# A change to a kernel

A Trainium2 kernel in Tile. Each change is traced through the code before it is run; then its result is given, and at the end why.

## The inputs

From the reference program:

~~~python
D_MODEL = 1024
BATCH = 1
SEQ = 256
DEPTH = 2
HEAD_DIM = 64
A_Q_HEADS = 8
A_KV_HEADS = 2
A_GROUP = A_Q_HEADS // A_KV_HEADS
A_WINDOW = 128
A_BLOCK = 128
B_HEADS = 8
GRID_W = 64
NA_KH = 8
NA_KW = 16
RET_HEADS = 8
RET_DK = D_MODEL // RET_HEADS
RET_DV = 2 * D_MODEL // RET_HEADS
RET_CHUNK = 128
D_FF = 4 * D_MODEL
N_EVEN = (DEPTH + 1) // 2
N_ODD = DEPTH // 2
EVEN_SPLITS = (A_Q_HEADS * HEAD_DIM, A_KV_HEADS * HEAD_DIM, A_KV_HEADS * HEAD_DIM,
               B_HEADS * HEAD_DIM, B_HEADS * HEAD_DIM, B_HEADS * HEAD_DIM)
EVEN_IN = sum(EVEN_SPLITS)
EVEN_MIX = (A_Q_HEADS + B_HEADS) * HEAD_DIM
ODD_SPLITS = (RET_HEADS * RET_DK, RET_HEADS * RET_DK, RET_HEADS * RET_DV, RET_HEADS * RET_DV)
ODD_IN = sum(ODD_SPLITS)
ODD_MIX = RET_HEADS * RET_DV
RMS_EPS = 1e-6
GN_EPS = 1e-5
DEPTH_2 = 1
MOBA_HEADS = 8
MOBA_BLOCK = 256
MOBA_TOPK = 3
MOBA_Q_CHUNK = 8
DSA_HEADS = 8
DSA_TOPK = 256
DSA_Q_CHUNK = 16
IDX_HEADS = 8
IDX_DIM = 64
MEM_LEN = 256
X_HEADS = 4
def setup_inputs(seed=0):
    out = dict(first_inputs(seed))
    for name, value in second_inputs(seed + 1).items():
        if name != "x":
            out[name + "_2"] = value
    return out
def setup_inputs(seed=0):
    import zlib
    import numpy as np
    out = dict(_drawn_inputs(seed))
    spreads = {}
    factors = {'attn_norm_e': 5.679,
     'q_norm_a': 8.0,
     'k_norm_a': 8.0,
     'sink_a': 8.0,
     'q_norm_b': 8.0,
     'k_norm_b': 8.0,
     'rpb_b': 8.0,
     'ret_norm_o': 3.434,
     'ret_gn_o': 7.131,
     'mem_2': 3.498,
     'g_in_2': 8.0,
     'b_merge_2': 8.0,
     'g_mem_2': 8.0,
     'w_mem_kv_2': 3.345,
     'w_up_cross_2': 3.334}
    for name, (base, spread) in spreads.items():
        noise = np.random.default_rng([zlib.crc32(name.encode()), seed]).standard_normal(out[name].shape)
        drawn = base * np.exp(spread * noise) if base else spread * noise
        out[name] = __import__('jax').numpy.asarray(drawn.astype(out[name].dtype))
    for name, factor in factors.items():
        out[name] = (out[name] * factor).astype(out[name].dtype)
    return out
~~~

## The kernel

This version passes the check below. Parts that the changes do not touch are left out, as marked.

~~~python
from contextlib import ExitStack
import numpy as np
import concourse.bass as bass
import concourse.tile as tile
from concourse import mybir
F32 = mybir.dt.float32
F32R = mybir.dt.float32r
AF = mybir.ActivationFunctionType
ALU = mybir.AluOpType
AX = mybir.AxisListType
PSUM = bass.MemoryType.PSUM
P = 128
S = 256
D = 1024
NT = 2
RMS_EPS = 1e-6
GN_EPS = 1e-5
NEG = -1e30
PAD = 32
G_ATTN, G_MLP0, G_MLP1, G_RET, G_GN, G_IN, G_MEM = 0, 8, 16, 24, 32, 48, 56
# ... lines 21 to 28 stand in the diff
def halfway(pool, n, dt, **kw):
    return pool.tile([P, n + 32], dt, **kw)[:, 16:16 + n]
class Pools:
    def __init__(self, tc, ctx, name):
        self.lines = ctx.enter_context(tc.tile_pool(name=name, bufs=1))
        self.mid = ctx.enter_context(tc.tile_pool(name=name + "_h", bufs=1))
        self.rest = ctx.enter_context(tc.tile_pool(name=name + "_s", bufs=1))
    def tile(self, shape, dt, **kw):
        n = 4
        for d in shape[1:]:
            n *= d
        return (self.rest if n % 512 else self.lines).tile(shape, dt, **kw)
    def half(self, n, dt, **kw):
        return halfway(self.mid, n, dt, **kw)
class Task:
    def __init__(self, gen, seq, prio, cond):
        self.gen, self.seq, self.prio, self.cond = gen, seq, prio, cond
class Kernel:
    RAW, WB, LOOK = 4, 5, 3
# ... lines 48 to 55 stand in the diff
        self.smallp = ctx.enter_context(tc.tile_pool(name="small", bufs=1))
        self.smallp.tile([P, PAD], F32, name="pad")
        self.mainp = ctx.enter_context(tc.tile_pool(name="main", bufs=1))
        self.wp = ctx.enter_context(tc.tile_pool(name="wp", bufs=1))
        self.ps = ctx.enter_context(tc.tile_pool(name="ps", bufs=1, space=PSUM))
        self.now = 0.0
        self.free = {"T": 0.0, "A": 0.0, "V": 0.0, "P": 0.0, "D": 0.0}
        self.ready, self.used, self.touch = {}, {}, {}
        self.tasks, self.seq, self.cur = [], 0, None
        self.res = {}
        self.banks = [0.0] * 8
        self.ev = {}
        self.mpool = None
    def spawn(self, gen, delay=0.0, prio=1):
        self.seq += 1
        self.tasks.append(Task(gen, self.seq, prio, ("at", self.now + delay)))
    def fire(self, *keys, at=0.0):
        for k in keys:
            self.ev[k] = at
    def give(self, name, n=1):
        self.res[name] += n
# ... lines 77 to 99 left out
        self.cur = task
# ... lines 101 to 105 left out
        task.cond = y if isinstance(y, tuple) else ("at", self.now + y)
    def drive(self, gen):
        self.spawn(gen, prio=self.FILL)
        while self.tasks:
            ready, later = [], []
            for task in self.tasks:
# ... lines 112 to 117 left out
                prio = task.prio() if callable(task.prio) else task.prio
# ... lines 119 to 126 left out
    def _cols(ap):
        lo = hi = ap.offset % ap.ap[0][0]
        for step, n in ap.ap[1:]:
            lo, hi = lo + min(0, step * (n - 1)), hi + max(0, step * (n - 1))
        return ap.tensor.name, lo, hi
    def _mark(self, table, ap, t, eng):
        name, lo, hi = self._cols(ap)
        table[name] = [w for w in table.get(name, ()) if w[0] < lo or w[1] > hi] + [(lo, hi, t, eng)]
    def _last(self, table, ap, eng):
        name, lo, hi = self._cols(ap)
        t = 0.0
        for a, b, end, e in table.get(name, ()):
            if a <= hi and lo <= b:
                if e == eng:
                    lat = 0.0 if eng == "T" else 0.12
                else:
                    lat = self.LAT if eng == "T" else 0.2 if e == "T" else 0.13
                t = max(t, end + lat)
        return t
# ... lines 146 to 175 left out
    def act(self, out, in_, func, bias=None, scale=1.0, accum_out=None):
        kw = {}
        ins, outs = [in_], [out]
        if bias is not None:
            kw["bias"] = bias
            ins.append(bias)
        if accum_out is not None:
            kw["accum_out"] = accum_out
            outs.append(accum_out)
        if not isinstance(scale, float):
            ins.append(scale)
        cost = self._n(out) / 1200 + 0.093 * (len(ins) + len(outs) - 1) - (0.042 if in_.space == PSUM else 0.0)
        end = yield from self._op("A", cost, outs, ins)
        self.nc.scalar.activation(out, in_, func, scale=scale, **kw)
        return end
    def vtt(self, out, a, b, op):
        end = yield from self._op("V", self._n(out) / 960 + 0.07, [out], [a, b])
        self.nc.vector.tensor_tensor(out, a, b, op=op)
        return end
    def vts(self, out, a, s1, s2, op0, op1=None):
        ptr = [s for s in (s1, s2) if s is not None and not isinstance(s, float)]
        fast = 2 if out.space == a.space else 1
        end = yield from self._op("V", self._n(out) / (960 * fast) + 0.07 + 0.06 * len(ptr), [out], [a] + ptr)
        if op1 is None:
            self.nc.vector.tensor_scalar(out, a, s1, s2, op0)
        else:
            self.nc.vector.tensor_scalar(out, a, s1, s2, op0, op1)
        return end
    def vstt(self, out, a, s, b, op0, op1):
        ptr = [] if isinstance(s, float) else [s]
        end = yield from self._op("V", self._n(out) / 960 + 0.07 + 0.06 * len(ptr), [out], [a, b] + ptr)
        self.nc.vector.scalar_tensor_tensor(out, a, s, b, op0, op1)
        return end
    def vttr(self, out, a, b, scale, init, op0, op1, acc):
        ptr = [] if isinstance(init, float) else [init]
        end = yield from self._op("V", self._n(out) / 960 + 0.08 + 0.06 * len(ptr), [out, acc], [a, b] + ptr)
# ... lines 212 to 214 left out
        end = yield from self._op("V", self._n(out) / 960 + 0.07, [out], [a])
# ... lines 216 to 218 left out
        end = yield from self._op("V", self._n(a) / 960 + 0.07, [out], [a])
# ... lines 220 to 222 left out
        end = yield from self._op("V", self._n(out) * 0.0064 + 0.07, [out], [a])
        self.nc.vector.reciprocal(out, a)
        return end
    def ptt(self, out, a, b, op):
        end = yield from self._op("P", self._n(out) * 0.0021 + 0.1, [out], [a, b])
        self.nc.gpsimd.tensor_tensor(out, a, b, op=op)
        return end
    def rsqrt(self, out, in_, n):
        end = yield from self._op("P", 0.1 + 0.23 + 0.165 * n, [out], [in_])
        self.nc.gpsimd.tensor_tensor(out, in_, self.mhalf[:, :n], op=ALU.pow)
        return end
    def pdma(self, out, in_):
        self.nc.gpsimd.dma_start(out, in_)
        self.free["P"] = max(self.free["P"], self.now) + 1.04
    def mt(self, shape, name, dt=F32, bufs=1):
        n = 4
        for d in shape[1:]:
            n *= d
        pool = self.smallp if n % 2048 else self.mainp
        return pool.tile(shape, dt, name=name, tag=name, bufs=bufs)
    def bank(self):
        return self.ps.tile([P, 512], F32, name="bank", tag="bank", bufs=8)
# ... lines 245 to 249 left out
        self.touch[out.tensor.name] = (self.free["T"], "T")
    def mm(self, out, lhsT, rhs, start, stop, shared=False):
        self.nc.tensor.matmul(out, lhsT, rhs, start=start, stop=stop, skip_group_check=shared)
        n = out.shape[-1]
        self._pe((n if rhs.dtype == F32R else 4 * max(n, P)) / 2400.0 + self.MMC, out)
    def mm3(self, out, xh, xl, wh, wl, start, stop):
        self.mm(out, xh, wh, start, False)
        self.mm(out, xh, wl, False, False)
        self.mm(out, xl, wh, False, stop)
    def transpose(self, out, in_):
        self.nc.tensor.transpose(out, in_, self.ident)
        self._pe(0.107, out)
    def split(self, hi, lo, src, scale=None):
# ... lines 263 to 265 left out
        yield from self.act(hi, src, AF.Copy, scale=scale)
# ... lines 267 to 269 left out
        add = lambda name, n, w=512: seq.extend([(name, w)] * n)
# ... lines 271 to 304 left out
    def load(self, eng, out, in_):
        eng.dma_start(out, in_)
        n = out.shape[0] * self._n(out) * 4
        self.free["D"] += max(n / 360e3, 0.18)
        self._mark(self.ready, out, self.free["D"] + 1.7, "D")
    def w_dma(self, a=None, b=4):
        i = self.wdma
        if i >= len(self.wseq):
            return
        name, w = self.wseq[i]
        n = 4 * w
        src = self.aps[name][self.woff[i]:self.woff[i] + P * n].rearrange("(p f) -> p f", p=P)
        if i not in self.wraw:
            self.wraw[i] = self.wp.tile([P, 2048], F32, name="raw", tag="raw", bufs=self.RAW)
        raw = self.wraw[i]
        if i < 2:
            for k in range(a or 0, b):
                self.load(self.nc.sync, raw[:, k * w:(k + 1) * w], src[:, k * w:(k + 1) * w])
        else:
            self.nc.sync.dma_start(raw[:, :n], src)
            t0 = max(self.free["D"], self.rawfree[i - self.RAW] if i >= self.RAW else 0.0)
            self.free["D"] = t0 + P * n * 4 / 360e3
            self._mark(self.ready, raw, self.free["D"] + 2.2, "D")
        if b == 4:
            self.wdma += 1
# ... lines 330 to 339 left out
    def w_hi(self):
        for n in range(2 * len(self.wseq)):
# ... lines 342 to 346 left out
            raw = self.wraw[n // 2][:, (n % 2) * m:(n % 2 + 1) * m]
            hi = self.w_tile("hi", n)
# ... lines 349 to 352 left out
    def w_lo(self):
        for n in range(2 * len(self.wseq)):
# ... lines 355 to 357 left out
            raw = self.wraw[n // 2][:, (n % 2) * m:(n % 2 + 1) * m]
            hi = self.whi[n]
            lo = self.w_tile("lo", n)
# ... lines 361 to 368 left out
            if n % 2 == 1:
                del self.wraw[n // 2]
                self.rawfree.append(t)
                self.w_dma()
    def w_get(self, h, j, lo=True):
        if h > self.hcur:
            self.hcur, self.hstart = h, max(self.now, self.free["T"])
        yield ("ev", ("w", h, j) if lo else ("hi", h, min(j, len(self.w_parts(h)) - 1)))
        w = self.wseq[h // 2][1]
        js = slice(j * w, (j + 1) * w)
        parts = [v[:, js] for v in (self.whalf[h] if lo else (self.whi[h],))]
        yield ("op", "T", [], parts)
        return parts if lo else parts[0]
    def w_done(self, h):
        while len(self.wfree) <= h:
            del self.whalf[len(self.wfree)], self.whi[len(self.wfree)]
            self.wfree.append(self.free["T"])
    def panel(self, xT, key, task, tmajor=False):
        xh, xl = xT
        yield ("acq", "bank", 2, 1)
        out = [self.bank(), self.bank()]
        h0 = self.wcur
        self.wcur += 4
        w = self.wseq[h0 // 2][1]
# ... lines 393 to 418 stand in the diff
        out = [self.bank(), self.bank()]
        h0 = self.wcur
        self.wcur += 4
        for k0, n in ((0, 2), (2, 2), (4, 4)):
            for f in range(4):
                o = out[f // 2][:, f % 2 * S:(f % 2 + 1) * S]
                fs = slice(f * P, (f + 1) * P)
                for k in range(k0, k0 + n):
                    yield ("ev", (key, 0, k // 4), (key, 1, k // 4))
                    h = h0 + k // 2
                    wh, wl = yield from self.w_get(h, k % 2)
                    self.mm(o, wh[:, fs], xh[:, k, :], k == 0 and f % 2 == 0, False, True)
                    self.mm(o, wh[:, fs], xl[:, k, :], False, False, True)
                    self.mm(o, wl[:, fs], xh[:, k, :], False, k == 7, True)
                    if f == 3 and k % 2 == 1:
                        self.w_done(h)
                    if k == 7 and f % 2 == 1:
                        self.spawn(task(f // 2, out[f // 2]))
    def proj(self, xT, k0, nk, acc, first, last, key, task=None, cmajor=False):
        xh, xl = xT
        for kg in range(0, nk, 4):
            h0 = self.wcur
            self.wcur += 4
            order = [(c, t) for c in range(2) for t in range(NT)]
            end = last and kg + 4 == nk
            if end and not cmajor:
                order = [(c, t) for t in range(NT) for c in range(2)]
            for c, t in order:
                for j in range(4):
                    k = k0 + kg + j
                    yield ("ev", (key, t, k // 4))
                    h = h0 + c * 2 + j // 2
                    wh, wl = yield from self.w_get(h, j % 2)
                    tk = slice(t * P, (t + 1) * P)
                    kx = k % xh.shape[1]
                    self.mm3(acc[t][c], xh[:, kx, tk], xl[:, kx, tk], wh, wl, first and kg + j == 0,
                             last and kg + j == nk - 1)
                    if t == 1 and j % 2 == 1:
                        self.w_done(h)
                    if end and j == 3:
                        self.spawn(task(t, c, acc[t][c]))
    def boundary(self, scale, key, gcol, xT, st):
        def task(t, c, acc):
            if scale is not None:
                yield ("ev", ("r2", t))
            xs = self.x[t][:, c * 512:(c + 1) * 512]
            if scale is None:
                yield from self.vtt(xs, acc, xs, ALU.add)
            else:
                yield from self.vstt(xs, acc, scale[t], xs, ALU.mult, ALU.add)
# ... lines 469 to 475 stand in the diff
        yield ("acq", "nraw", 1)
        yield ("rdy", x[:, c * 512:(c + 1) * 512])
        yield ("acq", "bank", 1)
        ps = self.bank()
        yield ("op", "T", [], [x[:, c * 512:(c + 1) * 512]])
        for j in range(4):
            k = c * 4 + j
# ... lines 483 to 505 stand in the diff
            ms = self.mt([P, 1], f"ms{t}", bufs=2)
            yield from self.vts(ms, ss[t][:, 0:1], ss[t][:, 1:2], 1.0 / D, ALU.add, ALU.mult)
            yield from self.vts(ms, ms, RMS_EPS, None, ALU.add)
            yield from post(t, ms)
        return [ss[0], ss[1], [], [], fin]
    def xT_tiles(self):
        return [self.mt([P, 8, S], n, F32R) for n in ("xh", "xl")]
    def heads_T(self, src, dst, t, key, scale=1.0):
        n = src.shape[1] // P
        yield ("rdy", src)
        yield ("acq", "bank", 1)
        ps = self.bank()
        yield ("op", "T", [], [src])
        for i in range(n):
            self.transpose(ps[:, i * P:(i + 1) * P], src[:, i * P:(i + 1) * P])
        pv = ps[:, :n * P].rearrange("p (i q) -> p i q", i=n)
        end = yield from self.act(dst[:, :n, t * P:(t + 1) * P], pv, AF.Copy, scale=scale)
        self.done(ps)
        self.fire(key, at=end)
    def split_T(self, src, hi, lo, k0, t, key, scale=None):
        n = src.shape[1] // P
        yield ("rdy", src)
        yield ("acq", "bank", 1)
        ps = self.bank()
# ... lines 530 to 534 left out
        else:
            pv = ps[:, :n * P].rearrange("p (i q) -> p i q", i=n)
            hi, lo = (v[:, k0:k0 + n, t * P:(t + 1) * P] for v in (hi, lo))
        end = yield from self.split(hi, lo, pv, scale)
        self.done(ps)
        self.fire(key, at=end)
    def full_head(self, pool, q, kT, v, den, o, col, w, done):
        yield ("acq", "bank", 1)
        ps = self.bank()
# ... lines 544 to 555 left out
        ps = self.bank()
# ... lines 557 to 561 left out
        pT = pool.tile([P, 512], F32, name="pT", tag="pT", bufs=self.hb)
# ... lines 563 to 569 left out
    def even_head(self, pool, q, kT, v, o, j, tab, init, sink=None):
        yield ("acq", "bank", 1)
        ps = self.bank()
# ... lines 573 to 579 left out
        tb = yield from tab()
# ... lines 581 to 602 left out
        ps = self.bank()
# ... lines 604 to 624 left out
    def causal_head(self, pool, qT, kT, v, tabs, den, o, col, done):
        rng = [(0, P), (P, 3 * P)]
        yield ("acq", "bank", 1)
        ps = self.bank()
# ... lines 629 to 640 left out
        ps = self.bank()
# ... lines 642 to 644 left out
        pT = pool.tile([P, 512], F32, name="pT", tag="pT", bufs=self.hb)
# ... lines 646 to 652 left out
    def heads(self, name, n, wait, make, post):
# ... lines 654 to 656 left out
        self.res["hd" + name] = self.hb
        self.res["hn" + name] = 0
        def done():
            self.give("hd" + name)
            self.give("hn" + name)
        for i in range(n):
            yield ("acq", "hd" + name, 1)
            self.spawn(make(i, o, done))
        yield ("acq", "hn" + name, n)
        yield from post(o)
    def run(self):
        nc, aps = self.nc, self.aps
        self.plan()
        x = [self.mt([P, D], f"x{t}") for t in range(NT)]
        self.x = x
        const = self.mt([P, K_MAIN], "const")
        self.cols = self.mt([P, N_COLS], "cols")
# ... lines 674 to 690 stand in the diff
        nc.vector.memset(self.mhalf, -0.5)
        self.kx = self.mt([P, 4, S], "kx")
        self.vx = [self.mt([P, 512], f"vx{t}") for t in range(NT)]
        self.spawn(self.warm(), prio=20)
        self.spawn(self.w_hi())
        self.spawn(self.w_lo())
        self.drive(self.main())
    def warm(self):
        zero = self.vx[1][:, :P]
        self.nc.vector.memset(zero, 0.0)
        zero = zero.bitcast(mybir.dt.bfloat16)
        yield ("acq", "bank", 1)
        ps = self.bank()
# ... lines 704 to 709 stand in the diff
    def main(self):
        self.first()
        yield from self.even()
        yield from self.mlp(0)
        yield from self.odd()
        yield from self.mlp(1)
        yield from self.hybrid()
    def first(self):
        self.r, self.em = [None] * 2, [None] * 2
        def post(t, ms):
            self.r[t] = self.mt([P, 1], f"r{t}", bufs=2)
            yield from self.rsqrt(self.r[t], ms, 1)
            self.em[t] = self.mt([P, 1], f"em{t}")
            end = yield from self.vts(self.em[t], ms, RMS_EPS, None, ALU.mult)
            self.fire(("st", "e", t), at=end)
            return
# ... lines 726 to 762 stand in the diff
            qn = pool.tile([P, 512], F32, name="qn", tag="qn", bufs=2)
            yield from self.act(qn[:, :w], ps[:, :w], AF.Square)
            st = pool.tile([P, 8], F32, name="st", tag="st", bufs=2)
            yield from self.vreduce(st[:, :nh], qn[:, :w].rearrange("p (h d) -> p h d", d=64), ALU.add)
            yield from self.vts(st[:, :nh], st[:, :nh], 1.0 / 64, self.em[t], ALU.mult, ALU.add)
            yield from self.rsqrt(st[:, :nh], st[:, :nh], nh)
            yield from self.vtt(qn[:, :w].rearrange("p (h d) -> p h d", d=64), ps[:, :w].rearrange("p (h d) -> p h d", d=64),
                     vap(st[:, :nh], [[1, nh], [0, 64]]), ALU.mult)
            return qn[:, :w]
        def qk_task(key, nh, dst, scale, vdst=None):
            def task(t, ps):
                yield ("ev", ("st", "e", t))
                yield ("acq", "qn", 1)
                if vdst is not None:
                    yield from self.split(vap(vdst[t][0], [[P, 2], [1, 64]]), vap(vdst[t][1], [[P, 2], [1, 64]]),
                               vap(ps[:, P:], [[64, 2], [1, 64]]), self.r[t])
                qn = yield from qk_norm(ps, t, nh)
                self.done(ps)
                yield from self.heads_T(qn, dst, t, (key, t), scale)
                self.give("qn")
            return task
        def v_task(key, dst, r):
            def task(t, ps):
                yield ("ev", ("st", "m", t))
                end = yield from self.act(dst[t], ps, AF.Copy, scale=r[t])
                self.done(ps)
                self.fire((key, t), at=end)
            return task
        qTa = pool.tile([P, 4, S], F32, name="qTa", tag="qTa")
        kTa = pool.tile([P, 1, S], F32, name="kTa")
        va = [[pool.half(256, F32R, name=f"va{n}{t}") for n in "hl"] for t in range(NT)]
        def pads():
            for v, n in [(v, 1) for t in range(NT) for v in va[t]] + [(v, 4) for t in range(NT) for v in vb[t]]:
                yield from self.act(vap(v[:, 64:], [[192, n], [1, 64]]), vap(self.const[:, K_CM:], [[0, n], [1, 64]]), AF.Copy)
        self.spawn(pads(), 12.0, self.LOW)
        qTb = pool.tile([P, 4, S], F32, name="qTb", tag="qTb")
# ... lines 799 to 805 stand in the diff
            if i == 1:
                yield ("ev", *((("s", j) for j in range(8, 16))))
                if not oT[1]:
                    oT[1] += [pool.tile([P, 4, S], F32R, name="o", tag=n) for n in ("qTa", "qTb")]
            end = yield from self.split(oT[i][0][:, js, :], oT[i][1][:, js, :], o.rearrange("p (j q) -> p j q", j=2))
            self.done(o)
            self.fire(("o4", g), at=end)
            if ("o4", g ^ 1) in self.ev:
                self.fire(("oT", 0, i), ("oT", 1, i), at=end)
        def even_heads():
            self.res["hd"] = self.hb
            for j in range(16):
                if j == 0:
                    yield ("ev", ("qa", 0), ("qa", 1), ("ka", 0), ("ka", 1))
                if j == 8:
                    yield ("ev", "tb", *((n, t) for n in ("qb", "kb", "vb") for t in range(NT)))
                if j % 4 == 0:
                    yield ("acq", "bank", 1, 2)
                    o = self.bank()
                    self.spawn(out_group(j // 4, o))
                yield ("acq", "hd", 1)
                self.spawn(head_a(j, o) if j < 8 else head_b(j - 8, o))
        memT = [pool.tile([P, 8, S], F32R, name=n) for n in ("mh", "ml")]
        rm = [None] * 2
        def mem_post(t, ms):
            rm[t] = pool.tile([P, 1], F32, name=f"rm{t}")
            end = yield from self.rsqrt(rm[t], ms, 1)
            self.fire(("st", "m", t), at=end)
            return
# ... lines 835 to 859 stand in the diff
        self.spawn(even_heads())
        yield from self.panel(self.xT, "xe", qk_task("qb", 8, qTb, gg[:, 1:2]))
        yield from self.panel(self.xT, "xe", qk_task("kb", 8, kTb, 1.0))
        def head_b(h, o):
            rows = slice(64 * (h % 2), 64 * (h % 2) + 64)
            def tab():
                return tb[:, h]
                yield
            vc = slice(h // 2 * 192 + h % 2 * 64, h // 2 * 192 + h % 2 * 64 + P)
            return self.even_head(pool, lambda t: qTb[rows, h // 2, t * P:(t + 1) * P], kTb[rows, h // 2, :],
                                  lambda kt: (vb[kt][0][:, vc], vb[kt][1][:, vc]), o, 8 + h, tab, 3e38)
        def vb_task(t, ps):
            yield ("ev", ("st", "e", t))
            for e in range(2):
                hi, lo = (vap(v[:, e * P:], [[192, 4], [1, 64]]) for v in vb[t])
                end = yield from self.split(hi, lo, vap(ps[:, e * 64:], [[P, 4], [1, 64]]), self.r[t])
            self.done(ps)
            self.fire(("vb", t), at=end)
        yield from self.panel(self.xT, "xe", vb_task)
        def kx_task(t, ps):
            yield ("ev", ("st", "m", t))
# ... lines 881 to 895 left out
        self.r2 = [None] * 2
# ... lines 897 to 902 left out
        self.st = self.stats(post)
        self.xT = self.xT_tiles()
# ... lines 905 to 908 left out
    def _mlp(self, pool, i):
        key = f"m{i}"
# ... lines 911 to 914 left out
            def task(b, ps):
                yield ("acq", "h" + key, 1)
                h = pool.tile([P, 512], F32, name="h", tag="h", bufs=3)
                yield from self.act(h, ps, AF.Relu)
                self.done(ps)
                yield from self.vtt(h, h, h, ALU.mult)
                if j not in hTs:
                    hTs[j] = [pool.tile([P, 4, S], F32R, name=n, tag=n, bufs=2) for n in ("hh", "hl")]
                ks = slice(2 * b, 2 * b + 2)
                end = yield from self.split(hTs[j][0][:, ks, :], hTs[j][1][:, ks, :],
                                            h.rearrange("p (k q) -> p k q", k=2))
                self.fire((key + "h", b, j), at=end)
                self.give("h" + key)
# ... lines 928 to 931 left out
        for j in range(NG):
# ... lines 933 to 935 left out
            if j == NG - 1:
                r2 = self.r2
# ... lines 938 to 945 left out
    def mlp_out(self, hT, acc, first, last, task):
        hh, hl = hT
        h0 = self.wcur
        self.wcur += 4
        order = [(c, t) for c in range(2) for t in range(NT)]
        if last:
            order = [(c, t) for t in range(NT) for c in range(2)]
        for c, t in order:
            for j in range(4):
                h = h0 + c * 2 + j // 2
                wh, wl = yield from self.w_get(h, j % 2)
                tk = slice(t * P, (t + 1) * P)
# ... lines 958 to 977 left out
        self.st = self.stats(post)
        self.xT = self.xT_tiles()
# ... lines 980 to 982 left out
    def _odd(self, pool):
        nc, cols = self.nc, self.cols
        const = pool.tile([P, 768], F32, name="consto")
# ... lines 986 to 1010 left out
        KO = 2 * S + 16
        def qk_task(hp, qk):
            def task(t, ps):
                yield ("acq", "nat", 1)
                nat = pool.tile([P, 512], F32, name="nat", tag="nat", bufs=2)
                yield from self.act(nat, ps, AF.Copy)
                self.done(ps)
                yield from self.split_T(nat, *(vap(v[:, t * P:], [[KO, 2], [S, 2], [1, P]]) for v in qk), None, t,
                                        ("rqk", hp, t))
                self.give("nat")
            return task
        def v_task(hp, vv):
            def task(t, ps):
                yield ("ev", ("st", "o", t))
                end = yield from self.split(vv[t][0], vv[t][1], ps, vs[t])
                self.done(ps)
                self.fire(("rv", hp, t), at=end)
            return task
        def g_task(hp, sg):
            def task(t, ps):
                yield ("ev", ("st", "o", t))
                yield ("acq", "nat", 1)
                th = pool.tile([P, 512], F32, name="th", tag="nat", bufs=2)
                yield from self.act(th, ps, AF.Tanh, scale=hr[t])
                end = yield from self.vstt(sg[t], th, 1.0, ps, ALU.add, ALU.mult)
                self.done(ps)
                self.give("nat")
                self.fire(("rg", hp, t), at=end)
            return task
        def head(hp, hh, qk, vv, sg):
# ... lines 1041 to 1050 left out
            for jt in range(2):
                js = slice(KO + hh * S + jt * P, KO + hh * S + (jt + 1) * P)
                qs = slice(hh * S, (hh + 1) * S)
                self.mm3(ps[:, jt * S:(jt + 1) * S], qk[0][:, js], qk[1][:, js], qk[0][:, qs], qk[1][:, qs], True, True)
            at = pool.tile([P, 512], F32, name="at", tag="at", bufs=2)
# ... lines 1056 to 1132 left out
    def hybrid_input(self):
        const = self.const
# ... lines 1135 to 1145 left out
        self.st = self.stats(post)
        self.xT = self.xT_tiles()
# ... lines 1148 to 1150 left out
    def _hybrid(self, pool):
        nc, aps, const, x = self.nc, self.aps, self.const, self.x
# ... lines 1153 to 1157 left out
        def rope(ps, t, nh, rep=1):
# ... lines 1159 to 1176 left out
            def task(t, ps):
                yield ("ev", ("st", "h", t))
                yield ("acq", "ra", 1)
                a = yield from rope(ps, t, 8)
                self.done(ps)
                yield from self.heads_T(a, dst, t, (key, t), scale)
                self.give("ra")
            return task
        def v_task(key, dst):
            def task(t, ps):
                yield ("ev", ("st", "h", t))
                end = yield from self.act(dst[t], ps, AF.Copy, scale=r[t])
                self.done(ps)
                self.fire((key, t), at=end)
# ... lines 1191 to 1198 left out
            def task(t, ps):
                yield ("ev", ("st", "h", t))
                yield ("acq", "ra", 1)
                th = pool.tile([P, 512], F32, name="th", tag="ra", bufs=2)
                yield from self.act(th, ps, AF.Tanh, scale=hr[t])
                end = yield from self.vstt(sgs[key][t], th, 1.0, ps, ALU.add, ALU.mult)
                self.give("ra")
                self.done(ps)
                self.fire((key, t), at=end)
# ... lines 1208 to 1216 left out
                def task(t, ps, c=c, bc=bc):
                    yield ("ev", ("st", "h", t))
                    g = out[t][c]
                    yield from self.vstt(g, ps, r[t], bc, ALU.mult, ALU.add)
                    self.done(ps)
                    yield from self.act(g, g, AF.Tanh, scale=0.5)
                    self.fire(("mg", br, t, c))
# ... lines 1224 to 1259 left out
        def up(br, key, mg, last=False):
            yT = yTs[key]
            for c in range(2):
                yield ("acq", "bank", 2, 1)
                acc = [self.bank(), self.bank()]
                h0 = self.wcur
                self.wcur += 2
                for t in range(NT):
                    yield ("ev", (key + "y", t))
                    for j in range(4):
                        wh, wl = yield from self.w_get(h0 + j // 2, j % 2)
                        tk = slice(t * P, (t + 1) * P)
# ... lines 1272 to 1297 left out
        def index_task():
# ... lines 1299 to 1314 left out
            for t in range(NT):
                w = P * (t + 1)
                cur = sc[t]
                for rd in range(8):
# ... lines 1319 to 1324 left out
                    cur = nxt
# ... lines 1326 to 1340 left out
        def branch(key, tabs, wait):
# ... lines 1342 to 1349 left out
            self.spawn(self.heads(key, 8, [(key + n, t) for n in "qkv" for t in range(NT)] + wait, head,
# ... lines 1351 to 1380 left out
        def final(t, c, ps):
# ... lines 1382 to 1386 left out
            junk = self.mt([P, 512], "nraw", bufs=2)
# ... lines 1388 to 1399 left out
            for c2 in range(2):
# ... lines 1401 to 1403 left out
                else:
                    yield from self.act(ot, ot, AF.Copy, scale=rt)
                (nc.sync, nc.scalar)[c2].dma_start(aps["out"][t * P:(t + 1) * P, c2 * 512:(c2 + 1) * 512], ot)
            self.fire(("out", t))
        yield from self.proj(uT, 0, 8, acc, True, True, "u", final)
        yield ("ev", ("out", 0), ("out", 1))
def _pack(w, panels, kmajor=False):
# ... lines 1411 to 1415 left out
    for c, g in idx:
        a, b = panels[c]
        blk = w[g * 512:(g + 1) * 512, a:b].reshape(4, P, b - a).transpose(1, 0, 2)
        blocks.append(np.ascontiguousarray(blk).reshape(-1))
    return np.concatenate(blocks)
def _uniform(n, w=512):
    return [(i, i + w) for i in range(0, n, w)]
def _columns(v):
    return np.ascontiguousarray(np.asarray(v).reshape(-1, P).T)
def _constants():
# ... lines 1426 to 1438 stand in the diff
    inv = np.power(np.float32(10000.0), -np.arange(32, dtype=np.float32) * np.float32(2.0) / np.float32(64))
    for t in range(NT):
        ang = ((p + t * P).astype(np.float32) * inv[None, :].astype(np.float32)).astype(np.float64)
        co, si = np.cos(ang), np.sin(ang)
# ... lines 1443 to 1453 stand in the diff
                    (G_MEM, i["g_mem_2"][0])):
        t = _columns(v)
        cols[:, base:base + t.shape[1]] = t
    for base, n in ((C_QA, "q_norm_a"), (C_KA, "k_norm_a"), (C_QB, "q_norm_b"), (C_KB, "k_norm_b")):
        cols[:, base] = np.tile(i[n][0], 2)
    cols[:, C_SINK:C_SINK + 8] = i["sink_a"][0][None, :]
    cols[:, C_DEC:C_DEC + 8] = i["decay_fwd_o"][0][None, :]
# ... lines 1461 to 1470 stand in the diff
                        [(0, 512), (512, 768), (768, 1280), (1280, 1792), (1792, 2304)])
    wo = i["w_out_e"][0]
    oa = wo[:512].reshape(8, 64, D)[A_ORDER].reshape(512, D)
    f["w_out_e"] = _pack(np.concatenate([oa, wo[512:]], 0), _uniform(D), kmajor=True)
    w = i["w_in_o"][0]
    parts = []
    for hp in range(4):
        parts += [w[:, hp * 256:(hp + 1) * 256], w[:, D + hp * 256:D + (hp + 1) * 256],
                  w[:, 2 * D + hp * 512:2 * D + (hp + 1) * 512], w[:, 4 * D + hp * 512:4 * D + (hp + 1) * 512]]
    f["w_in_o"] = _pack(np.concatenate(parts, 1), _uniform(6 * D))
    f["w_out_o"] = _pack(i["w_out_o"][0], _uniform(D), kmajor=True)
    for l in range(2):
        f[f"w_mlp_in{l}"] = _pack(i["w_mlp_in"][l], _uniform(4 * D))
        f[f"w_mlp_out{l}"] = _pack(i["w_mlp_out"][l], _uniform(D), kmajor=True)
    f["w_mem"] = _pack(i["w_mem_kv_2"][0], _uniform(D))
# ... lines 1486 to 1497 left out
def build(nc, arrays, taps=()):
    aps = {n: nc.dram_tensor("in_" + n, a.shape, F32, kind="ExternalInput").ap() for n, a in arrays.items()}
    aps["out"] = nc.dram_tensor("out_0", (S, D), F32, kind="ExternalOutput").ap()
# ... lines 1501 to 1512 left out
~~~

## The check

Each version is built for the chip and then run in the instruction-level simulator with its race detector on. The run must end, and the outputs must be finite and agree with the reference within bounds. A version can fail by a data race, a semaphore race, a deadlock, NaN or inf, wrong values, a read of memory that it has not written, or a refusal by the build. The simulator fills memory that was never written with NaN and refuses most reads of bytes that still belong to an earlier tile. Tile gives a tile its slot at its first write; tiles of one tag take their slots in the order in which the code first writes them, while other ready work may be reordered; a deadlock over slots is found when the kernel is built.

## Change 1, to the kernel above

~~~diff
--- before.py
+++ after.py
@@ -21,8 +21,7 @@
 C_QA, C_KA, C_QB, C_KB, C_SINK, C_DEC = 64, 65, 66, 67, 68, 76
 N_COLS = 92
 K_ID, K_CM, K_CC, K_SS, K_MAIN = 0, 128, 384, 512, 640
-K_DIST, K_WM, K_EVEN = 640, 1024, 1088
-K_DPOS, K_DNEG, N_CONST = 1088, 1472, 1856
+K_DPOS, K_DNEG, N_CONST = 640, 1024, 1408
 A_ORDER = [0, 4, 1, 5, 2, 6, 3, 7]
 def vap(ap, dims):
     return bass.AP(ap.tensor, ap.offset, [ap.ap[0]] + [list(d) for d in dims])
@@ -48,8 +47,7 @@
     URG, LAT, MMC = 3.5, 0.3, 0.0035
     HB, EB = 3, 4
     MEM, BIAS = 14.0, 30.0
-    SC = (3,)
-    DMA0, X1, FINE, XP = 1.5, 2, 4, 8
+    DMA0, FINE = 1.5, 4
     FILL, LOW, IDLE = 9, 5, 7
     def __init__(self, ctx, tc, aps, taps=None):
         self.tc, self.nc, self.aps, self.ctx = tc, tc.nc, aps, ctx
@@ -393,26 +391,40 @@
         order = [(t, k) for k0, n in ((0, 2), (2, 2), (4, 4)) for t in range(NT) for k in range(k0, k0 + n)]
         if tmajor:
             order = [(t, k) for t in range(NT) for k in range(8)]
-        order = [(t, k, 3) for t, k in order]
-        if h0 == 0:
-            order = [(t, k, n) for t in range(NT) for k0 in (0, 4) for n in (1, 2) for k in range(k0, k0 + 4)]
-        for t, k, n in order:
+        for t, k in order:
             yield ("ev", (key, t, k // 4))
             h = h0 + k // 2
             o, tk = out[t][:, :w], slice(t * P, (t + 1) * P)
-            if n == 1:
-                wh = yield from self.w_get(h, k % 2, False)
-                self.mm(o, xh[:, k, tk], wh, k == 0, False)
-                continue
             wh, wl = yield from self.w_get(h, k % 2)
-            if n == 3:
-                self.mm(o, xh[:, k, tk], wh, k == 0, False)
-            self.mm(o, xh[:, k, tk], wl, False, False)
-            self.mm(o, xl[:, k, tk], wh, False, k == 7)
+            self.mm3(o, xh[:, k, tk], xl[:, k, tk], wh, wl, k == 0, k == 7)
             if t == 1 and k % 2 == 1:
                 self.w_done(h)
             if k == 7:
                 self.spawn(task(t, out[t]))
+    def first_panel(self, xT, key, task):
+        xh, xl = xT
+        yield ("acq", "bank", 2, 1)
+        out = [self.bank(), self.bank()]
+        self.wcur += 4
+        for step in range(9):
+            if step < 8:
+                k = step
+                yield ("ev", (key + "h", k))
+                wh = yield from self.w_get(k // 2, k % 2, False)
+                for t in range(NT):
+                    self.mm(out[t], xh[:, k, t * P:(t + 1) * P], wh, k == 0, False)
+            if step > 0:
+                k = step - 1
+                yield ("ev", (key + "l", k))
+                wh, wl = yield from self.w_get(k // 2, k % 2)
+                for t in range(NT):
+                    tk = slice(t * P, (t + 1) * P)
+                    self.mm(out[t], xh[:, k, tk], wl, False, False)
+                    self.mm(out[t], xl[:, k, tk], wh, False, k == 7)
+                    if k == 7:
+                        self.spawn(task(t, out[t]))
+                if k % 2 == 1:
+                    self.w_done(k // 2)
     def panel_T(self, xT, key, task):
         xh, xl = xT
         yield ("acq", "bank", 2, 1)
@@ -469,7 +481,25 @@
             self.done(acc)
             yield from self.norm_half(self.x[t], t, c, key, gcol, xT, st)
         return task
-    def norm_half(self, x, t, c, key, gcol, xT, st, scalar=False):
+    def gain_split(self, src, k, key, gcol, xT):
+        hi, lo = (v[:, k, :] for v in xT)
+        g = self.cols[:, gcol + k:gcol + k + 1]
+        end = yield from self.act(hi, src, AF.Copy, scale=g)
+        self.fire((key + "h", k), at=end)
+        end = yield from self.vstt(lo, src, g, hi.bitcast(F32), ALU.mult, ALU.subtract)
+        self.fire((key + "l", k), at=end)
+        if k % 4 == 3:
+            self.fire((key, 0, k // 4), (key, 1, k // 4), at=end)
+    def square_half(self, x, t, c, st, junk):
+        yield from self.act(junk, x[:, c * 512:(c + 1) * 512], AF.Square, accum_out=st[t][:, c:c + 1])
+        self.give("nraw")
+        st[2 + t].append(c)
+        if len(st[2 + t]) == 2:
+            yield from st[4](t)
+    def squares(self, x, t, c, st):
+        yield ("acq", "nraw", 1)
+        yield from self.square_half(x, t, c, st, self.mt([P, 512], "nraw", bufs=2))
+    def norm_half(self, x, t, c, key, gcol, xT, st):
         xh, xl = xT
         ks = slice(c * 4, c * 4 + 4)
         tk = slice(t * P, (t + 1) * P)
@@ -483,23 +513,13 @@
             self.transpose(ps[:, j * P:(j + 1) * P], x[:, k * P:(k + 1) * P])
         raw = self.mt([P, 512], "nraw", bufs=2)
         g = self.cols[:, gcol + c * 4:gcol + c * 4 + 4]
-        if scalar:
-            for k in range(4):
-                js = slice(k * P, (k + 1) * P)
-                yield from self.act(raw[:, js], ps[:, js], AF.Copy, scale=g[:, k:k + 1])
-        else:
-            yield from self.vtt(raw.rearrange("p (k q) -> p k q", k=4), ps.rearrange("p (k q) -> p k q", k=4),
-                                vap(g, [[1, 4], [0, P]]), ALU.mult)
+        yield from self.vtt(raw.rearrange("p (k q) -> p k q", k=4), ps.rearrange("p (k q) -> p k q", k=4),
+                            vap(g, [[1, 4], [0, P]]), ALU.mult)
         self.done(ps)
         end = yield from self.split(xh[:, ks, tk], xl[:, ks, tk], raw.rearrange("p (k q) -> p k q", k=4))
         self.fire((key, t, c), at=end)
         self.cur.prio = self.LOW
-        junk = raw
-        yield from self.act(junk, x[:, c * 512:(c + 1) * 512], AF.Square, accum_out=st[t][:, c:c + 1])
-        self.give("nraw")
-        st[2 + t].append(c)
-        if len(st[2 + t]) == 2:
-            yield from st[4](t)
+        yield from self.square_half(x, t, c, st, raw)
     def stats(self, post):
         ss = [self.mt([P, 2], f"ss{t}", bufs=2) for t in range(NT)]
         def fin(t):
@@ -674,17 +694,21 @@
         self.ident = const[:, K_ID:K_ID + P]
         self.const = const
         self.res["nraw"] = 2
+        self.evctx = ExitStack()
+        self.evpool = Pools(self.tc, self.evctx, "ev")
+        xT = self.evpool.tile([P, 8, 384], F32, name="tb", tag="tb").rearrange("p h k -> p (h k)")[:, :8 * S]
+        self.xTraw = xT = xT.rearrange("p (k q) -> p k q", k=8)
         self.free["D"] = self.DMA0
-        self.load(nc.scalar, self.ident, aps["const"][:, :P])
-        self.load(nc.sync, x[0][:, :512], aps["x"][0:P, :512])
+        self.load(nc.scalar, xT[:, 0:2], aps["xT"][:, 0:2])
+        self.w_dma(0, 2)
         self.load(nc.scalar, self.cols, aps["cols"])
-        self.load(nc.sync, x[0][:, 512:], aps["x"][0:P, 512:])
-        self.w_dma()
-        self.w_dma(0, self.X1)
-        self.load(nc.sync, x[1][:, :512], aps["x"][P:2 * P, :512])
-        self.load(nc.sync, x[1][:, 512:], aps["x"][P:2 * P, 512:])
-        self.w_dma(self.X1, 4)
-        self.load(nc.sync, const[:, P:], aps["const"][:, P:K_MAIN])
+        self.load(nc.sync, xT[:, 2:4], aps["xT"][:, 2:4])
+        self.w_dma(2, 4)
+        self.load(nc.sync, xT[:, 4:8], aps["xT"][:, 4:8])
+        self.w_dma(0, 4)
+        for t in range(NT):
+            self.load(nc.sync, x[t], aps["x"][t * P:(t + 1) * P, :])
+        self.load(nc.sync, const, aps["const"][:, :K_MAIN])
         for _ in range(self.RAW - 2):
             self.w_dma()
         self.mhalf = self.mt([P, 16], "mhalf")
@@ -704,6 +728,8 @@
         yield 1.4
         while self.hcur < 3:
             yield ("op", "T", [], [])
+            if self.hcur == 3:
+                break
             self.nc.tensor.matmul(ps[:, :256], zero[:, :P], zero[:, :256], start=True, stop=True)
             self._pe(0.213 if self.now < 7 else 0.11, ps)
         self.done(ps)
@@ -726,37 +752,28 @@
             yield
         st = self.stats(post)
         self.xT = self.xT_tiles()
+        for k in range(8):
+            self.spawn(self.gain_split(self.xTraw[:, k, :], k, "xe", G_ATTN, self.xT))
         for t in range(NT):
             for c in range(2):
-                self.spawn(self.norm_half(self.x[t], t, c, "xe", G_ATTN, self.xT, st, 2 * t + c in self.SC),
-                           prio=(1, self.XP)[t])
+                self.spawn(self.squares(self.x[t], t, c, st), prio=self.LOW)
     def even(self):
-        with ExitStack() as ctx:
-            yield from self._even(Pools(self.tc, ctx, "ev"))
+        with self.evctx:
+            yield from self._even(self.evpool)
     def _even(self, pool):
         nc, aps, cols = self.nc, self.aps, self.cols
         self.res["qn"] = 2
         self.hb = self.EB
-        const = pool.tile([P, K_EVEN - K_MAIN], F32, name="conste")
-        nc.sync.dma_start(const, aps["const"][:, K_MAIN:K_EVEN])
-        dist, wmask = const[:, K_DIST - K_MAIN:K_DIST - K_MAIN + 384], const[:, K_WM - K_MAIN:K_WM - K_MAIN + 64]
         gg = pool.tile([P, 2], F32, name="gg")
         for i, (cq, ck) in enumerate(((C_QA, C_KA), (C_QB, C_KB))):
             yield from self.vstt(gg[:, i:i + 1], cols[:, cq:cq + 1], 0.125, cols[:, ck:ck + 1], ALU.mult, ALU.mult)
         nsink = pool.tile([P, 8], F32, name="nsink")
         yield from self.vts(nsink, cols[:, C_SINK:C_SINK + 8], -1.0, None, ALU.mult)
-        tb = pool.tile([P, 8, 6 * 64], F32, name="tb")
+        tb = pool.tile([P, 8, 384], F32, name="tb", tag="tb")
         def bias_tables():
-            rp = aps["rpb"]
-            for r2 in range(2):
-                src = bass.AP(rp.tensor, rp.offset + r2 * 48 * 64 * P + 63, [[P - 1, 64], [64 * P, 48], [1, 64]])
-                self.pdma(tb[r2 * 64:(r2 + 1) * 64].rearrange("p h (j k) -> p (h j) k", k=64), src)
-            yield 15.0
-            wm = vap(wmask, [[0, 12], [1, 64]])
-            for h in range(0, 8, 2):
-                tv = tb[:, h:h + 2].rearrange("p h (j k) -> p (h j) k", k=64)
-                yield from self.ptt(tv, tv, wm, ALU.add)
-            self.fire("tb", at=self._last(self.ready, tb, "T"))
+            self.pdma(tb.rearrange("p h k -> p (h k)"), aps["rpb"])
+            yield 8.0
+            self.fire("tb", at=self.now)
         self.spawn(bias_tables(), self.BIAS, self.LOW)
         def qk_norm(ps, t, nh):
             w = nh * 64
@@ -799,7 +816,15 @@
         kTb = pool.tile([P, 4, S], F32, name="kTb")
         vb = [[pool.half(768, F32R, name=f"vb{n}{t}") for n in "hl"] for t in range(NT)]
         oT = [[pool.tile([P, 4, S], F32R, name=f"o{n}0") for n in "hl"], []]
-        self.res["pT"], self.res["tab"] = 2, 2
+        self.res["pT"], self.res["tab"] = 2, 3
+        tabs = {}
+        def distances():
+            for j in range(8):
+                yield ("acq", "tab", 1)
+                tabs[j] = pool.tile([P, 384], F32, name="tab", tag="tab", bufs=3)
+                self.pdma(tabs[j], aps["dist"][A_ORDER[j]])
+                self.fire(("tab", j), at=self.now + 3.0)
+        self.spawn(distances(), 12.0, self.LOW)
         def out_group(g, o):
             yield ("ev", *((("pv", j) for j in range(4 * g, 4 * g + 4))))
             i, js = g // 2, slice(2 * (g % 2), 2 * (g % 2) + 2)
@@ -835,25 +860,29 @@
             yield
         def mem_task():
             st = self.stats(mem_post)
-            for t in range(NT):
+            def fetch(src):
                 mem = pool.tile([P, D], F32, name="mem", tag="mem", bufs=1)
-                nc.sync.dma_start(mem, aps["mem"][t * P:(t + 1) * P, :])
+                nc.sync.dma_start(mem, src)
                 self.free["D"] = max(self.free["D"], self.now) + 1.5
                 self._mark(self.ready, mem, self.free["D"] + 2.2, "D")
+                return mem
+            for t in range(NT):
+                mem = fetch(aps["mem"][t * P:(t + 1) * P, :])
                 for c in range(2):
-                    self.cur.prio = self.LOW
-                    yield from self.norm_half(mem, t, c, "xm", G_MEM, memT, st)
+                    yield from self.squares(mem, t, c, st)
+            for c in range(2):
+                mem = fetch(aps["memT"][:, c * D:(c + 1) * D]).rearrange("p (k q) -> p k q", k=4)
+                for k in range(4):
+                    yield from self.gain_split(mem[:, k, :], c * 4 + k, "xm", G_MEM, memT)
         self.spawn(mem_task(), self.MEM, self.LOW)
-        yield from self.panel(self.xT, "xe", qk_task("qa", 8, qTa, gg[:, 0:1]), tmajor=True)
+        yield from self.first_panel(self.xT, "xe", qk_task("qa", 8, qTa, gg[:, 0:1]))
         yield from self.panel(self.xT, "xe", qk_task("ka", 2, kTa, 1.0, va))
         def head_a(j, o):
             h, n = A_ORDER[j], j % 2
             rows, vc = slice(64 * n, 64 * n + 64), slice(64 * n, 64 * n + P)
             def tab():
-                yield ("acq", "tab", 1)
-                tile_ = pool.tile([P, 384], F32, name="tab", tag="tab", bufs=2)
-                yield from self.vts(tile_, dist, -(2.0 ** -(h + 1)), None, ALU.mult)
-                return tile_
+                yield ("ev", ("tab", j))
+                return tabs.pop(j)
             return self.even_head(pool, lambda t: qTa[rows, j // 2, t * P:(t + 1) * P], kTa[rows, 0, :],
                                   lambda kt: (va[kt][0][:, vc], va[kt][1][:, vc]), o, j, tab,
                                   nsink[:, h:h + 1], cols[:, C_SINK + h:C_SINK + h + 1])
@@ -1426,13 +1455,7 @@
     c = np.zeros((P, N_CONST), np.float32)
     p = np.arange(P)[:, None]
     c[:, K_ID:K_ID + P] = np.eye(P)
-    d = np.abs(np.arange(384)[None, :] - P - p)
-    c[:, K_DIST:K_DIST + 384] = np.where(d <= 128, d, 1e30)
     c[:, K_CM + P:K_CM + 2 * P] = np.where(np.arange(P)[None, :] <= p, 0.0, NEG)
-    qc = p % 64
-    st = np.clip(qc - 8, 0, 48)
-    kc = np.arange(64)[None, :]
-    c[:, K_WM:K_WM + 64] = np.where((kc >= st) & (kc < st + 16), 0.0, NEG)
     diff = np.arange(384)[None, :] - P - p
     c[:, K_DPOS:K_DPOS + 384] = np.maximum(diff, 0)
     c[:, K_DNEG:K_DNEG + 384] = np.maximum(-diff, 0)
@@ -1443,11 +1466,22 @@
         c[:, K_CC + t * 64:K_CC + (t + 1) * 64] = np.concatenate([co, co], 1)
         c[:, K_SS + t * 64:K_SS + (t + 1) * 64] = np.concatenate([-si, si], 1)
     return c
+def _bias(rpb):
+    r2, qc = np.arange(P)[:, None, None] // 64, np.arange(P)[:, None, None] % 64
+    row, kc = np.arange(6)[None, :, None], np.arange(64)[None, None, :]
+    first = np.clip(qc - 8, 0, 48)
+    inside = (kc >= first) & (kc < first + 16)
+    vals = rpb[:, 5 - r2 + row, np.clip(kc - qc + 15, 0, 30)].transpose(1, 0, 2, 3)
+    return np.where(inside[:, None], vals, np.float32(NEG)).reshape(P, 8 * 384)
 def _layout(inputs):
     i = {k: np.asarray(v) for k, v in inputs.items()}
     f = {}
     f["x"] = i["x"][0]
     f["mem"] = i["mem_2"][0]
+    f["xT"] = f["x"].T.reshape(8, P, S).transpose(1, 0, 2)
+    f["memT"] = f["mem"].T.reshape(8, P, S).transpose(1, 0, 2).reshape(P, 8 * S)
+    d = np.abs(np.arange(384)[None, :] - P - np.arange(P)[:, None])
+    f["dist"] = np.where(d <= 128, d, 1e30)[None] * -(2.0 ** -(np.arange(8)[:, None, None] + 1.0))
     cols = np.zeros((P, N_COLS), np.float32)
     for base, v in ((G_ATTN, i["attn_norm_e"][0]), (G_MLP0, i["mlp_norm"][0]), (G_MLP1, i["mlp_norm"][1]),
                     (G_RET, i["ret_norm_o"][0]), (G_GN, i["ret_gn_o"][0]), (G_IN, i["g_in_2"][0]),
@@ -1461,10 +1495,7 @@
     cols[:, C_DEC + 8:C_DEC + 16] = i["decay_bwd_o"][0][None, :]
     f["cols"] = cols
     f["const"] = _constants()
-    rpb = np.zeros((2, 8, 6, P), np.float32)
-    for r2 in range(2):
-        rpb[r2, :, :, 48:79] = i["rpb_b"][0][:, 5 - r2:11 - r2, :]
-    f["rpb"] = np.tile(rpb, 64)
+    f["rpb"] = _bias(i["rpb_b"][0])
     w = i["w_in_e"][0]
     qa = w[:, :512].reshape(D, 8, 64)[:, A_ORDER].reshape(D, 512)
     f["w_in_e"] = _pack(np.concatenate([qa, w[:, 512:]], 1),
~~~

### Trace

1. Hunks in order.
   - Constants: K_DIST, K_WM and K_EVEN go; K_DPOS is 640, N_CONST 1408. SC, X1, XP go.
   - `panel` loses its h0 == 0 path; `first_panel` is new (two PSUM banks, weight halves 0 to 3).
   - `gain_split`, `square_half`, `squares` are new; `norm_half` loses `scalar`.
   - `run`: the "ev" pools open early, a tile of tag "tb" holds transposed x, and loads are reordered.
   - `warm` gains a break. `first` spawns eight `gain_split` and four `squares`.
   - `_even`: conste goes, tb is filled by one DMA, and tag "tab" has three buffers filled by `distances`. `mem_task` fetches four tiles of tag "mem".
   - Host: `_bias`, xT, memT, dist.

2. Shapes of transposed x. The tile is 8*384 = 3072 elements; the first 2048 are viewed as k=8, q=256. `f["x"].T.reshape(8, P, S).transpose(1, 0, 2)` gives (128, 8, 256) with [p, k, q] = x[q, 128k+p]. The loads cover 0:2, 2:4 and 4:8, hence all eight planes. Elements 2048 to 3071 are unwritten, but no line reads them under this tile. The read is clean.

3. Does the second tile of tag "tb" get the slot safely? Its first write is `self.pdma(tb.rearrange(...), aps["rpb"])`, after BIAS = 30. The earlier tile's readers are the two instructions of each `gain_split`, which need only three DMAs and cols. They are spawned before `even` starts, at prio 1 against LOW for the bias task. The write therefore waits for instructions coded earlier, none of which depends on tb. Both tiles have one shape. No cycle.

4. Legality in `gain_split`. `act(hi, src, AF.Copy, scale=g)` reads a [128,256] SBUF plane and a [128,1] pointer scale; the removed scalar branch used the same form. `vstt(lo, src, g, hi.bitcast(F32), mult, subtract)` has two SBUF inputs and a pointer scalar, all from partition 0, so the Trainium skill's quadrant hazard for VectorE does not arise. It gives lo = src*g - hi. hi is written by the ACT instruction just before, and Tile orders that cross-engine read. Both outputs are F32R for the matmul.

5. `first_panel` by hand. Step 0: event ("xeh",0), `w_get(0,0,False)`, two matmuls with start=True, one per bank. Step 1: hi of k=1 (half 0, j=1), then ("xel",0) and both lo products of k=0. Step 2: hi of k=2 (half 1), lo of k=1, then `w_done(0)`. Step 8: lo of k=7, stop on the xl product, spawn for t, then `w_done(3)`. Each bank has one start, as its first matmul, so its has_written bits are cleared once, as the skill's PSUM page asks. The 24 products per t match `mm3` over eight k. Half 1's hi is needed before half 0 is done; LOOK = 3 suggests room, but `w_hi` is left out. The replaced path also took hi of k=0..3 (halves 0 and 1) before any lo, so the hi half needed ahead is no deeper.

6. Could a later panel read planes not yet written? `self.fire((key, 0, k // 4), (key, 1, k // 4))` fires when k%4 is 3, though the eight tasks are separate, so k=3 might end before k=2. `first_panel` waits on every h and l event before returning, and the "ka" panel follows it with `yield from`. For memory the eight splits run in sequence inside `mem_task`, so k=3 implies 0 to 2. Closed.

7. Weight loads. `w_dma(0, 2)` loads quarters 0 and 1 of raw 0 without advancing; `w_dma(2, 4)` loads 2 and 3 and advances; `w_dma(0, 4)` loads all of raw 1; RAW-2 = 2 more follow. Four raws for four slots.

8. Semaphore-like counts. `squares` acquires one nraw and `square_half` gives one; `norm_half` acquires one and calls `square_half` with its raw tile. With two squares per t, `st[4](t)` runs once for c = 0 and 1. These tasks take no bank, so tasks holding banks for ("st","e",t) cannot block them. The x tiles are first rewritten in `boundary`, long after.

9. Tag "tab". res is 3; `distances` acquires, allocates, fills by DMA and fires ("tab", j), j = 0 to 7. Heads 0 to 3 may be alive (EB = 4): heads 0, 1, 2 have tables, while head 3 waits until one is given. The give is in left-out lines of `even_head`; eight heads once ran on a count of two with the acquire in `tab()`, so something gives it back. Head 0 never waits for table 3. A table's DMA write that waits for an old reader waits for a head whose own table is already written. No cycle is visible. `tabs.pop(j)` is a 2-D [128,384] tile, like `tb[:, h]`.

10. Table values. dist[h] = where(d<=128, d, 1e30) * -(2^-(h+1)), and `A_ORDER[j]` picks h: the former `vts` product. The largest magnitude is 5e29, finite. Old bias address: 63 + 127*qc + kc, mod 128 = 63 - qc + kc, less the pad 48 = kc - qc + 15: the index in `_bias`. Rows 5 - r2 + j also agree. The index arrays broadcast to (128,6,64), vals is (128,8,6,64) after transpose, and `inside[:, None]` is (128,1,1,64). At qc=63, kc=48 the index is 0; at qc=0, kc=15 it is 30; the clip never alters a kept value.

11. Memory tiles. Tag "mem" has one buffer and four successive [128,1024] tiles. Each fetch is coded after the last reader of the previous one. memT columns c*1024.. hold planes 4c to 4c+3, viewed as k=4, q=256, and the gain column uses c*4+k. Correct.

12. Is dist float64, and is xT non-contiguous? Both are so as built in `_layout`, while the DRAM tensors are F32. The end of `_layout` and the binding of arrays are left out; the verdict cannot rest on them, but some risk stays.

13. Constants. `_odd` takes a tile of 768 columns, and 1408 - 640 = 768. Its DMA line is left out; the removed name K_EVEN equalled the old K_DPOS, so an unseen use of it would fail. The printed uses are all gone.

14. Space. conste frees 448*4 = 1792 bytes per partition, and the third tab adds 384*4 = 1536: a net drop of 256. Pools "ev" open early, but `const`, `x` and the rest were already open around them, and `with self.evctx:` closes them where they closed before.

15. `warm`: after the yield it breaks when hcur is 3, still reaching `self.done(ps)`; only a matmul is skipped. The ident now arrives with the whole const by one DMA, coded before every transpose.

16. Weighing. No race, unwritten read or slot cycle follows from the printed lines. The riskiest new access is the bias DMA into the slot of transposed x, closed by the readers being coded 30 units earlier and by Tile's release of the slot. Remaining doubt: the dtype handling of dist and the left-out give of "tab". The forecast is a pass.

Verdict before the run: it passes the check (chance of passing: 85 in 100).

### Result

The version produced NaN or inf.

~~~text
NonfiniteError: vx1_109 has 56 nan elements, 0.1708984375%
~~~

## Trying a fix

The message names vx1_109: 56 NaN elements are 0.1708984375% of 32768, which is 128 by 256. That is the moving operand `zero[:, :256]` of `warm`, the first 128 F32 columns of `self.vx[1]` read as bfloat16. The memset makes them zero, but the memory values go into the same tile later. Half of the bfloat16 elements are then low halves of F32 words; about 1 in 256 of those 16384 looks like a NaN, or 64. So a warm matmul was coded after that write. The loop tests `self.hcur < 3`, then yields at priority 20, and may resume much later. The new guard `if self.hcur == 3:` catches only one value, while later panels carry `hcur` to 4 and beyond. The late resume likely comes from the new schedule. The repair must stop at any value from 3 up; a separate zero tile would only feed a useless matmul.

~~~diff
--- before.py
+++ after.py
@@ -729,5 +729,5 @@
         while self.hcur < 3:
             yield ("op", "T", [], [])
-            if self.hcur == 3:
+            if self.hcur >= 3:
                 break
             self.nc.tensor.matmul(ps[:, :256], zero[:, :P], zero[:, :256], start=True, stop=True)
~~~

After the yield the matmul is coded only while `hcur` is below 3, inside `first_panel` or before it, long before any value is written to `self.vx[1]`. The task still reaches `self.done(ps)`, so its bank is returned as before, and no space or count changes. Dropping one late matmul shifts the modelled schedule slightly. The remaining risk is a second fault that this stop hid, in the tables or the later layers, which the run had not compared yet. Chance of passing: 87 in 100.

The patched version passed the check.

The run confirms that a late warm matmul raised the NaN, and shows no second fault; the patched version was not run on a chip. The patch removes the read that the check refused and gives up only warm matmuls, whose results nothing reads. The forecast's "before any value is written to `self.vx[1]`" overlooks `self.nc.vector.memset(zero, 0.0)`. That memory values go into that tile is stated as fact but rests on left-out lines.

## Why change 1 failed

A guard tested after a yield must hold for every value the counter can have by then. `w_get` raises `hcur` whenever a new half is taken, while `warm` is parked. Before the change only the schedule, resuming `warm` earlier, can have protected the read.

Tile orders the late read after the write. `ps` is released unread, and by the Trainium skill's PSUM page the next group's `first_mm` overwrites it. So likely only the checker objects; on a chip, not run.

The trace in hindsight. Step 15 stopped short: "it breaks when hcur is 3, still reaching `self.done(ps)`; only a matmul is skipped." That holds for the value 3, but the step did not ask what happens when a parked task resumes with `hcur` at 4 or more. The step also never asked what the matmul reads: `zero = self.vx[1][:, :P]` aliases a tile kept for real data.

Step 16 then named the bias DMA into the "tb" slot as riskiest, which was not the place. The float64 and layout doubt of step 12 was no fault: the patched version keeps those lines. The exact resume moment rests on the kernel's own task loop in `drive`, whose deciding lines are left out.

To carry over. When a change guards a cooperative low-priority task by testing a rising counter after a yield, check that the test still holds if the counter has jumped past the value, and who has by then rewritten the memory the next instruction reads, above all through a bitcast.
